# A change to a kernel

A Trainium2 kernel in raw Bass. Each change is traced through the code before it is run; then its result is given, and at the end why.

## The inputs

From the reference program:

~~~python
D_MODEL = 1024
BATCH = 1
SEQ = 256
DEPTH = 1
N_MEM = 256
EPS = 1e-5
NEG = -1e30
BIG = 1e30
N_HEADS_A = 8
N_KV_A = 2
HG_A = N_HEADS_A // N_KV_A
DH_A = 64
CMP_BLOCK = 32
CMP_STRIDE = 16
SUB_PER_CMP = CMP_BLOCK // CMP_STRIDE
SLC_BLOCK = 64
SUB_PER_SLC = SLC_BLOCK // CMP_STRIDE
N_SEL = 16
WINDOW = 512
PHI_HIDDEN = 128
Q_BLOCK = 64
N_HEADS_B = 4
DH_B = 128
CONV_K = 4
CHUNK = 64
NSA_Q = N_HEADS_A * DH_A
NSA_KV = N_KV_A * DH_A
NSA_GATES = 3 * N_HEADS_A
M_INNER = N_HEADS_B * DH_B
IN_COLS = NSA_Q + 6 * NSA_KV + NSA_GATES + 2 * M_INNER + 2 * N_HEADS_B + 2 * D_MODEL
N_HEADS_X = 4
DH_X = D_MODEL // N_HEADS_X
N_EXPERTS = 32
TOP_K = 4
D_FF = D_MODEL
SWIGLU_LIMIT = 7.0
SWIGLU_ALPHA = 1.702
MOE_BLOCK = 256
kernel_name = 'hybrid_nsa_mlstm_moe_block'
~~~

The reference program's inputs, by name, type and shape:

~~~text
x: float32 [1, 256, 1024]
mem: float32 [1, 256, 1024]
g_mix: float32 [1, 1024]
w_in: float32 [1, 1024, 4384]
pe_cmp_k: float32 [1, 32, 64]
pe_cmp_v: float32 [1, 32, 64]
w_phi1_k: float32 [1, 2048, 128]
w_phi2_k: float32 [1, 128, 64]
w_phi1_v: float32 [1, 2048, 128]
w_phi2_v: float32 [1, 128, 64]
w_conv: float32 [1, 4, 512]
b_conv: float32 [1, 512]
w_q_m: float32 [1, 4, 128, 128]
w_k_m: float32 [1, 4, 128, 128]
w_v_m: float32 [1, 4, 128, 128]
b_i: float32 [1, 4]
b_f: float32 [1, 4]
mh_gain: float32 [1, 512]
skip_m: float32 [1, 512]
w_up_a: float32 [1, 512, 1024]
w_up_b: float32 [1, 512, 1024]
w_o_mix: float32 [1, 1024, 1024]
g_x: float32 [1, 1024]
g_mem: float32 [1, 1024]
w_q_x: float32 [1, 1024, 1024]
w_k_x: float32 [1, 1024, 1024]
w_v_x: float32 [1, 1024, 1024]
w_o_x: float32 [1, 1024, 1024]
g_ffn: float32 [1, 1024]
w_router: float32 [1, 1024, 32]
b_router: float32 [1, 32]
w_gu: float32 [1, 32, 1024, 2048]
b_gu: float32 [1, 32, 2048]
w_down: float32 [1, 32, 1024, 1024]
b_down: float32 [1, 32, 1024]
g_final: float32 [1024]
~~~

## The kernel

This version passes the check below. Parts that the changes do not touch are left out, as marked.

~~~python
from contextlib import ExitStack
import concourse.bass as bass
from concourse import mybir
F32 = mybir.dt.float32
I32 = mybir.dt.int32
ALU = mybir.AluOpType
ACT = mybir.ActivationFunctionType
AX = mybir.AxisListType
P = 128
T = 256
TT = T // P
D = 1024
C = D // P
EPS = 1e-5
NEG = -1e30
HA, DA = 8, 64
PAIRS = HA // 2
CMP_BLOCK, CMP_STRIDE = 32, 16
NCMP = T // CMP_STRIDE - 1
CW = 16
HM, DM = 4, 128
HX = 4
NE, TOPK = 32, 4
SLOTS = 64
MORE = T // SLOTS - 1
NBLK = NE + T * TOPK // SLOTS - 1
BCOL = 48
# ... lines 28 to 34 left out
GW = XM0 - KW0
GCOL = GW + 2 * HM
R_MIX, R_X, R_MEM, R_FFN, R_BC, R_WC, R_GAIN, R_SKIP, R_PEK, R_PEV = 0, 8, 16, 24, 32, 36, 52, 56, 64, 96
SLOT_N = 6
SLOT_W = 4096
PIECES = ["q", "kcvs", "kwg", "xm", "phik", "phiv", "op", "ga0", "ga1", "gb0", "gb1",
          "kx0", "kx1", "vx0", "vx1", "ua", "ub", "om0", "om1", "qx0", "qx1", "ox0", "ox1"]
LAST_USE = {"q": "q1", "kcvs": "ksvs", "kwg": "if", "xm": "xm1", "phik": "cmpB", "phiv": "cmpB", "op": "op1",
# ... lines 43 to 45 left out
DMAS = {"kwg": 2, "phik": 2, "phiv": 2}
EXPERT_PIECES = ["gu0", "gu1", "gu2", "gu3", "dn0", "dn1"]
HEADS = 2
FILL = [("ga", n) for n in range(4)] + [("gb", n) for n in range(4)] + \
       [("kx", n) for n in range(4)] + [("vx", n) for n in range(4)]
def filler_names(step):
    return [f"{k}{n}" for k, n in FILL[2 * step:2 * step + 2]]
def group_order():
    g = ["gmix", "tm0", "tm1", "tm2", "tm3", "q0", "q1", "vec", "kcvc", "ksvs", "kwvw", "gn", "if", "xm0", "xm1",
         "cmpA", "cmpB", "te0", "te1", "te2", "te3", "op0", "cmpT", "op1", "cmp2", "csA", "csB", "mt"]
    for h in range(HA + 1):
# ... lines 57 to 64 left out
        if 2 <= h <= 5:
            g += [f"mb{h - 2}", f"ms{h - 2}"]
        if h >= 2 and h % 2 == 0:
            g += [f"pv{h // 2 - 1}"]
        if h < HA:
# ... lines 70 to 80 left out
BANKS = 8
ROUTING = [("rt", 4), ("slot", 5), ("pos", 7), ("cnt", 6), ("rank", 7), ("meta", 6), ("blk", 7)]
def placed_groups():
    at, uses = {}, [0] * BANKS
    for name, b in [(name, i % BANKS) for i, name in enumerate(group_order())] + ROUTING:
        at[name] = (b, uses[b])
        uses[b] += 1
    return at
AT = placed_groups()
YB = 0
GBK, UBK, XBK, ZBK = 4, 5, 6, 7
def program(nc, A, out):
    ctx = ExitStack()
    with ctx:
        def sb(name, shape, dt=F32):
            return ctx.enter_context(nc.sbuf_tensor(name, shape, dt))
        def sem(name):
            return ctx.enter_context(nc.semaphore(name))
        ps = ctx.enter_context(nc.psum_tensor("ps", [P, BANKS, 512], F32))
# ... lines 100 to 131 left out
        def small(n):
            small_at[0] += n
            assert small_at[0] <= 512
            return sm[:, small_at[0] - n:small_at[0]]
# ... lines 136 to 201 left out
        posT = r_gb[0:NE, 352:608]
        gateT = r_gb[0:NE, 608:864]
        cnt = r_gb[0:NE, 864:865]
        ovf = r_gb[0:NE, 868:868 + MORE]
        ovs = r_gb[0:NE, 872:872 + MORE]
        sel3 = r_gb[0:NE, 880:880 + MORE * 16].rearrange("p (c b) -> p c b", c=MORE)
        rank = r_gb[0:NE, 928:928 + MORE]
        blksel = r_gb[0:NE, 944:944 + BCOL]
        blkoff = r_gb[0:NE, 992:992 + BCOL]
        idx16 = r_gb[:, 1040:1056]
# ... lines 212 to 217 left out
        gate_b = r_q[:, TT * BCOL:2 * TT * BCOL].rearrange("p (t b) -> p t b", t=TT)
        iota_s = r_q[:, 256:256 + 2 * SLOTS]
        cur = r_q[0:NE, 400:400 + SLOTS]
        bgu_rows = r_ga[0:NE, :]
        bdn_rows = r_so[0:NE, :]
        gfin = r_xm[:]
        odd_slot = [[r_at[:], r_mem[:]], [r_tp[:], r_hT[:]]]
        gain_ffn = vT[:, R_FFN:R_FFN + C].unsqueeze(2).broadcast_to([P, C, SLOTS])
        xg = r_memT[:, 0:512].rearrange("p (c s) -> p c s", c=C)
        gact, uact, sig, hact = (r_memT[:, 512:1024], r_memT[:, 1024:1536], r_memT[:, 1536:2048], r_kx[:, 0:512])
        hactT = r_kx[:, 512:1024].rearrange("p (c n s) -> p c n s", c=4, n=2)
        y_slot = r_kx[:, 1024:1536]
        place = r_dm[:, 0:128].rearrange("p (t s) -> p t s", t=TT)
# ... lines 231 to 261 left out
        g_limited, sig_done, h_ready = sem("g_limited"), sem("sig_done"), sem("h_ready")
        cur_ready, ht_done, hT_ready, g_chain = sem("cur_ready"), sem("ht_done"), sem("hT_ready"), sem("g_chain")
        pt_done, scat_ready = sem("pt_done"), sem("scat_ready")
        yslot_ready, scattered = sem("yslot_ready"), sem("scattered")
        fin_sq, fin_v, fin_std = sem("fin_sq"), sem("fin_v"), sem("fin_std")
        out_ready, out_sem = sem("out_ready"), sem("out_sem")
# ... lines 268 to 274 left out
        def bank(name):
            return ps[:, AT[name][0], :]
        def drained_of(eng, name):
            b, turn = AT[name]
            eng.wait_ge(drained[b], turn + 1)
        def filled_of(eng, name):
            b, turn = AT[name]
            eng.wait_ge(filled[b], turn + 1)
        def is_block(i, n):
            return isinstance(i, int) and i == n
        def wslot(name, rows_, width):
            return ring[:, slot_of[name], 0:rows_ * width].rearrange("p (c n) -> p c n", c=rows_)
        w_in = A["w_in"][0].rearrange("(c p) n -> p c n", p=P)
        def cols(w, a, b):
            return w[0].rearrange("(c p) n -> p c n", p=P)[:, :, a:b]
# ... lines 290 to 294 left out
        def _(sp):
# ... lines 296 to 299 left out
            def piece(name):
# ... lines 301 to 305 left out
                if name == "q":
                    pairs = [(w8, w_in[:, :, Q0:Q0 + 512])]
                elif name == "kcvs":
                    pairs = [(w8, w_in[:, :, KC0:KC0 + 512])]
                elif name == "kwg":
                    w = wslot(name, C, GCOL)
                    pairs = [(w[:, :, 0:GW], w_in[:, :, KW0:XM0]), (w[:, :, GW:GCOL], w_in[:, :, IF0:GA0])]
                elif name == "xm":
                    pairs = [(w8, w_in[:, :, XM0:XM0 + 512])]
                elif name in ("phik", "phiv"):
                    w = wslot(name, CMP_BLOCK, P)
                    src = A["w_phi1_" + name[-1]][0].rearrange("(s d) n -> d s n", d=DA)
                    pairs = [(w[g * DA:(g + 1) * DA], src) for g in range(2)]
                elif name == "op":
                    pairs = [(w8, w_in[:, :, OP0:OP0 + 512])]
                elif name[:2] in ("ga", "gb"):
                    a = (GA0 if name[1] == "a" else GB0) + 512 * int(name[2])
                    pairs = [(w8, w_in[:, :, a:a + 512])]
                elif name == "ua":
                    pairs = [(wslot(name, PAIRS, D), A["w_up_a"][0].rearrange("(c p) n -> p c n", p=P))]
                elif name == "ub":
                    pairs = [(wslot(name, HM, D), A["w_up_b"][0].rearrange("(c p) n -> p c n", p=P))]
                else:
# ... lines 329 to 358 left out
            def expert_piece(e, j):
                name = EXPERT_PIECES[j]
                s = eslot[name]
                if j < 4:
                    dst, src = ring[:, s].rearrange("p (k n) -> p k n", k=2), gu_dram[e, j]
                else:
                    dst, src = ring[:, s].rearrange("p (k n) -> p k n", k=4), dn_dram[e, j - 4]
                sp.dma_start(dst, src).then_inc(loaded[s], 16)
            def first_block(part):
                for j in part:
                    filled_of(sp, LAST_USE[PIECES[len(PIECES) + j - SLOT_N]])
                    expert_piece(0, j)
            def odd_half(e, j, k):
                sp.dma_start(odd_slot[j][k], gu_dram[e, j][:, k]).then_inc(odd_loaded[j], 16)
            def odd_heads(p):
                for j in range(HEADS):
                    sp.wait_ge(odd_freed[j], p)
                    for k in range(2):
                        odd_half(p * 2 + 1, j, k)
            def even_heads(p):
                for j in range(HEADS):
                    sp.wait_ge(freed[eslot[EXPERT_PIECES[j]]], p)
                    expert_piece(p * 2, j)
            def others(i):
                for j in range(HEADS, 6):
                    sp.wait_ge(freed[eslot[EXPERT_PIECES[j]]], i)
                    expert_piece(i, j)
# ... lines 386 to 407 left out
            with sp.If(nblk > NE):
                with sp.Fori(NE, nblk) as i:
                    e = sp.value_load(cnt_i[0:1, bass.ds(i - (NE - 1), 1)], min_val=0, max_val=NE - 1)
                    for j in range(6):
                        sp.wait_ge(freed[eslot[EXPERT_PIECES[j]]], i - NE // 2 if j < HEADS else i)
# ... lines 413 to 418 left out
        def _(pool):
            count = [0]
            def link(ins):
                count[0] += 1
                ins.then_inc(p_chain, 1)
                pool.wait_ge(p_chain, count[0])
# ... lines 425 to 449 left out
            pool.dma_start(bgu_rows, A["b_gu"][0]).then_inc(late_loaded, 16)
            pool.dma_start(bdn_rows, A["b_down"][0]).then_inc(late_loaded, 16)
            pool.dma_start(gfin, A["g_final"].rearrange("(a d) -> a d", a=1).partition_broadcast(P))\
                .then_inc(gfin_loaded, 16)
# ... lines 454 to 457 left out
            pool.iota(eidx, pattern=[[0, 2]], base=0, channel_multiplier=1, allow_small_or_imprecise_dtypes=True)
            pool.iota(iota_s, pattern=[[0, 2], [1, SLOTS]], base=0, channel_multiplier=0, allow_small_or_imprecise_dtypes=True)
            link(pool.memset(blksel, 0.0))
            pool.memset(blkoff, 0.0)
            pool.affine_select(out=blksel[:, 0:NE], in_=blksel[:, 0:NE], compare_op=ALU.not_equal, fill=1.0,
                               base=0, pattern=[[-1, NE]], channel_multiplier=1)
            pool.affine_select(out=strict, in_=ones[:], compare_op=ALU.is_gt, fill=0.0, base=0,
                               pattern=[[1, T]], channel_multiplier=-1).then_inc(consts, 1)
        @block.scalar
        def _(act):
            count = [0]
            def link(ins):
                count[0] += 1
                ins.then_inc(a_chain, 1)
                act.wait_ge(a_chain, count[0])
            def squares(n, name, src):
                for t in range(TT):
                    nc.scalar.activation(junk[name][:, t * D:(t + 1) * D], src[:, t], ACT.Square,
                                         accum_out=ss[:, 2 * n + t:2 * n + t + 1]).then_inc(sq_done, 1)
                act.wait_ge(msq_ready, n + 1)
                nc.scalar.activation(std[:, 2 * n:2 * n + 2], msq[:, 2 * n:2 * n + 2], ACT.Sqrt).then_inc(std_ready, 1)
            def gained(name, dst, g0, n):
                filled_of(act, name)
                b, _ = AT[name]
                for j in range(2):
                    last = nc.scalar.activation(dst[:, 2 * n + j], bank(name)[:, j * T:(j + 1) * T], ACT.Copy,
                                                scale=vT[:, g0 + 2 * n + j:g0 + 2 * n + j + 1])
                last.then_inc(drained[b], 1)
            def copy(name, dst, src, func=ACT.Copy, **kw):
                filled_of(act, name)
                nc.scalar.activation(dst, src, func, **kw).then_inc(drained[AT[name][0]], 1)
            def square_root_table():
                nc.scalar.activation(warm, warm, ACT.Sqrt)
# ... lines 491 to 529 left out
            def filler(name):
                kind, n = name[:2], int(name[2])
                if kind == "ga":
                    copy(name, sga[:, 2 * n:2 * n + 2], bank(name).rearrange("p (c t) -> p c t", c=2),
                         ACT.Exp, scale=-1.0)
                elif kind == "gb":
                    copy(name, sgb[:, 2 * n:2 * n + 2], bank(name).rearrange("p (c t) -> p c t", c=2),
                         ACT.Exp, scale=-1.0)
                elif kind == "kx":
                    copy(name, kx[:, 2 * n:2 * n + 2], bank(name).rearrange("p (c t) -> p c t", c=2))
            for h in range(HA + 1):
# ... lines 541 to 570 left out
                if h == 7:
                    act.wait_ge(var_ready, 1)
                    nc.scalar.activation(hst, lnm, ACT.Sqrt).then_inc(lstd_ready, 1)
                if h >= 2 and h % 2 == 0:
                    c = h // 2 - 1
                    copy(f"pv{c}", yaT[:, c], bank(f"pv{c}")[:, 0:T])
# ... lines 577 to 585 left out
            def cross_exp(h):
                act.wait_ge(cx_max, h + 1)
                for t in range(TT):
                    j = 2 * (h % 2) + t
                    last = nc.scalar.activation(px[h // 2][:, j], bank(f"sx{h}")[:, t * T:(t + 1) * T], ACT.Exp,
                                                bias=nmaxx[:, 2 * h + t:2 * h + t + 1], scale=rs16[:, t:t + 1],
                                                accum_out=rsumx[:, 2 * h + t:2 * h + t + 1])
                last.then_inc(drained[AT[f"sx{h}"][0]], 1)
            def cross_scale(h):
                act.wait_ge(cx_inv, h + 1)
                for t in range(TT):
                    j = 2 * (h % 2) + t
                    last = nc.scalar.activation(px[h // 2][:, j], px[h // 2][:, j], ACT.Copy,
                                                scale=rinvx[:, 2 * h + t:2 * h + t + 1])
                last.then_inc(cx_prob, 1)
            def cross_out(h):
                copy(f"ox{h}", oxT[:, 2 * h:2 * h + 2], bank(f"ox{h}").rearrange("p (c t) -> p c t", c=2))
# ... lines 603 to 622 left out
            def block_steps(i):
                act.wait_ge(g_limited, i + 1)
                nc.scalar.activation(sig, gact, ACT.Sigmoid, scale=1.702).then_inc(sig_done, 1)
                act.wait_ge(pt_done, i + 1)
                nc.scalar.activation(scat, ps[:, GBK, 0:T], ACT.Copy).then_inc(scat_ready, 1)
                act.wait_ge(freed[eslot["dn1"]], i + 1)
                nc.scalar.activation(y_slot, ps[:, ZBK, :], ACT.Copy).then_inc(yslot_ready, 1)
            block_steps(0)
            drained_of(act, "meta")
# ... lines 632 to 636 left out
            for t in range(TT):
                nc.scalar.activation(r_hT[:, t * D:(t + 1) * D],
                                     ps[:, YB + 2 * t:YB + 2 * t + 2, :].rearrange("p b n -> p (b n)"), ACT.Square,
                                     accum_out=ss[:, t:t + 1]).then_inc(fin_sq, 1)
            act.wait_ge(fin_v, 1)
            nc.scalar.activation(std[:, 0:2], msq[:, 0:2], ACT.Sqrt).then_inc(fin_std, 1)
        @block.tensor
        def _(pe):
            mm = nc.tensor.matmul
            def begin(name):
                b, turn = AT[name]
                if turn:
                    pe.wait_ge(drained[b], turn)
                return ps[:, b, :]
            def end(name, ins):
                ins.then_inc(filled[AT[name][0]], 1)
            def weights(name):
                pe.wait_ge(loaded[slot_of[name]], need[name])
            def transpose4(name, src, n):
                o = begin(name)
                for j in range(2):
                    for t in range(TT):
                        last = nc.tensor.transpose(o[:, j * T + t * P:j * T + t * P + P],
                                                   src[:, t, (2 * n + j) * P:(2 * n + j + 1) * P], ident[:])
                end(name, last)
            def feature_group(name, ws, src, kk=C, ready=None):
                o = begin(name)
                for j, w in enumerate(ws):
                    for k in range(kk):
                        if ready and j == 0:
                            ready(k)
                        last = mm(o[:, j * T:(j + 1) * T], w(k), src[:, k, :], start=(k == 0), stop=(k == kk - 1))
                return last
            def token_part(o, w, n, src, t, ready=None):
                for k in range(C):
                    if ready:
                        ready(k)
                    last = mm(o, src[:, k, t * P:(t + 1) * P], w[:, k, 0:n], start=(k == 0), stop=(k == C - 1))
                return last
            def stationary(w, j):
                return lambda k: w[:, k, j * P:(j + 1) * P]
            def chunks_of(prefix):
                return lambda k: drained_of(pe, f"{prefix}{k // 2}")
            pe.wait_ge(consts, 1)
            pe.wait_ge(gmix_loaded, 16)
# ... lines 682 to 724 left out
            for s in range(CMP_BLOCK):
                for g in range(2):
                    for kind in range(2):
                        a = 32 * (2 * g + kind)
                        last = mm(oo[g][a:a + NCMP, 0:P], blocks[g * DA:(g + 1) * DA, kind, s],
                                  (wk, wv)[kind][g * DA:(g + 1) * DA, s], start=(s == 0), stop=(s == CMP_BLOCK - 1))
                        if s == CMP_BLOCK - 1 and kind == 1:
                            end(("cmpA", "cmpB")[g], last)
            pe.wait_ge(xs_ready, 4)
# ... lines 734 to 789 left out
            for h in range(HA + 1):
# ... lines 791 to 833 left out
                if 3 <= h <= 6:
# ... lines 835 to 840 left out
                    mm(o[:, 0:DM + 1], dm[:, b, 0, 0:P], mv[:, 0, m, 0:DM + 1], start=True, stop=True)
                    mm(o[:, T:T + DM + 1], dm[:, b, 0, P:T], mv[:, 0, m, 0:DM + 1], start=True, stop=False)
                    last = mm(o[:, T:T + DM + 1], dm[:, b, 1, 0:P], mv[:, 1, m, 0:DM + 1], start=False, stop=True)
                    end(f"mn{m}", last)
                if 2 <= h <= 5:
                    m = h - 2
                    drained_of(pe, f"mq{m}")
                    o = begin(f"mb{m}")
                    end(f"mb{m}", mm(o[:, 0:T], ident[0:HM, m:m + 1].broadcast_to([HM, P]), mrow,
                                     start=True, stop=True))
                    o = begin(f"ms{m}")
                    mm(o[:, 0:T], mqk[:, m, 1, 0:P], mqk[:, m, 0], start=True, stop=True)
                    last = mm(o[:, T:T + P], mqk[:, m, 1, P:T], mqk[:, m, 0, P:T], start=True, stop=True)
                    end(f"ms{m}", last)
                if h >= 2 and h % 2 == 0:
                    c = h // 2 - 1
                    o = begin(f"pv{c}")
# ... lines 858 to 862 left out
                    for b in range(2):
                        for half in range(2):
                            mm(o[half * DA:(half + 1) * DA, 0:T], vsvw[:, b, 0, vg], pT[:, half, 0, b * T:(b + 1) * T],
                               start=(b == 0), stop=False)
                    for b in range(2):
                        for half in range(2):
                            mm(o[half * DA:(half + 1) * DA, P:T], vsvw[:, b, 1, vg],
                               pT[:, half, 1, b * P:(b + 1) * P], start=False, stop=False)
                    for half in range(2):
                        last = mm(o[half * DA:(half + 1) * DA, 0:T], vc[0:NCMP, g],
                                  pT[0:NCMP, half, 1, T:2 * T], start=False, stop=True)
                    end(f"pv{c}", last)
                if h < HA:
# ... lines 876 to 894 left out
            def token_group(prefix, piece_name, src, n, t, ready):
                weights(f"{piece_name}{n}")
                name = f"{prefix}{n}_{t}"
                end(name, token_part(begin(name), wslot(f"{piece_name}{n}", C, 512), 512, src, t, ready))
            def project_and_turn(prefix, piece_name, src, turned, ready):
# ... lines 900 to 910 left out
                transpose4(f"{turned}3", x_tok, 3)
            project_and_turn("om", "om", sga, "tx", lambda k: pe.wait_ge(merged_ready, k // 2 + 1))
            def cross_query(n):
                weights(f"qx{n // 2}")
                w = wslot(f"qx{n // 2}", C, 512)
                j = 2 * (n % 2)
                end(f"qx{n}", feature_group(f"qx{n}", [stationary(w, j), stationary(w, j + 1)], hT,
                                            ready=chunks_of("tx")))
            def cross_scores(h):
                drained_of(pe, f"qx{h}")
                o = begin(f"sx{h}")
                for t in range(TT):
                    for k in range(2):
                        last = mm(o[:, t * T:(t + 1) * T], qx[:, 2 * h + k, t * P:(t + 1) * P], kx[:, 2 * h + k],
                                  start=(k == 0), stop=(k == 1))
                end(f"sx{h}", last)
            def cross_turn(h):
                pe.wait_ge(cx_prob, h + 1)
                o = begin(f"pt{h}")
                for mt in range(2):
                    for t in range(TT):
                        last = nc.tensor.transpose(o[:, mt * T + t * P:mt * T + t * P + P],
                                                   px[h // 2][:, 2 * (h % 2) + t, mt * P:(mt + 1) * P], ident[:])
                end(f"pt{h}", last)
            def cross_values(h):
                drained_of(pe, f"pt{h}")
                o = begin(f"ox{h}")
                for k in range(2):
                    for mt in range(2):
                        last = mm(o[:, k * T:(k + 1) * T], vx[:, mt, (2 * h + k) * P:(2 * h + k + 1) * P],
                                  pxT[:, h % 2, mt], start=(mt == 0), stop=(mt == 1))
                end(f"ox{h}", last)
# ... lines 943 to 964 left out
            for t in range(TT):
                for n in range(2):
                    b = YB + 2 * t + n
                    drained_of(pe, [name for name in AT if AT[name][0] == b][-1])
                    mm(ps[:, b, :], ident[:], x_tok[:, t, n * 512:(n + 1) * 512], start=True, stop=False,
                       skip_group_check=True)
            pe.wait_ge(r_gate, 1)
            pe.wait_ge(consts, 2)
            o = begin("slot")
            mm(o[:, 0:NE], strict[:, 0:P], mask[:, 0], start=True, stop=True)
            mm(o[:, NE:2 * NE], strict[:, P:T], mask[:, 0], start=True, stop=False)
            end("slot", mm(o[:, NE:2 * NE], strict[:, 0:P], mask[:, 1], start=False, stop=True))
            def gather(i):
                pe.wait_ge(place_ready, i + 1)
                for c in range(C):
                    for t in range(TT):
                        last = mm(ps[:, XBK, c * SLOTS:(c + 1) * SLOTS], x_tok[:, t, c * P:(c + 1) * P],
                                  place[:, t], start=(t == 0), stop=(t == 1))
                last.then_inc(gathered, 1)
            def scatter():
                for t in range(TT):
                    for n in range(2):
                        half = slice(n * SLOTS, (n + 1) * SLOTS)
                        last = mm(ps[:, YB + 2 * t + n, :], scat[half, t * P:(t + 1) * P], y_slot[half, :],
                                  start=False, stop=False, skip_group_check=True)
                last.then_inc(scattered, 1)
            def halves(bk, stationary_, moving, start, stop):
                for n in range(2):
                    last = mm(ps[n * SLOTS:(n + 1) * SLOTS, bk, :], stationary_, moving(n), start=start, stop=stop,
                              skip_group_check=True)
                return last
            def slots_by_expert():
                o = begin("pos")
                mm(o[0:NE, 0:T], mask[:, 0], strict, start=True, stop=False)
                mm(o[0:NE, P:T], mask[:, 1], strict[:, 0:P], start=False, stop=True)
                for t in range(TT):
                    last = mm(o[0:NE, T + t * P:T + t * P + P], mask[:, t], ident[:], start=True, stop=True)
                end("pos", last)
            def gates_and_counts():
                pe.wait_ge(xg_ready, 1)
                o = begin("cnt")
                for t in range(TT):
                    mm(o[0:NE, t * P:(t + 1) * P], gate[:, t], ident[:], start=True, stop=True)
                for t in range(TT):
                    last = mm(o[0:NE, T:T + 1], mask[:, t], ones[:, 0:1], start=(t == 0), stop=(t == 1))
                end("cnt", last)
            def further_ranks():
                pe.wait_ge(r_ovf, 1)
                o = begin("rank")
                mm(o[0:NE, 0:MORE], strict[0:NE, 0:NE], ovf, start=True, stop=False)
                end("rank", mm(o[0:NE, 0:MORE], ones[0:NE, 0:NE], ovs, start=False, stop=True))
            def further_tables():
                pe.wait_ge(r_sel, 1)
                o = begin("meta")
                mm(o[0:1, 0:16], eidx[0:NE, 0:1], blksel[:, more], start=True, stop=True)
                end("meta", mm(o[0:1, 16:16 + MORE], ones[0:NE, 0:1], ovf, start=True, stop=True))
                o = begin("blk")
                for t in range(TT):
                    mm(o[:, t * 16:(t + 1) * 16], posT[:, t * P:(t + 1) * P], blksel[:, more], start=True, stop=False)
                    mm(o[:, t * 16:(t + 1) * 16], ones[0:NE, 0:P], blkoff[:, more], start=False, stop=True)
                    last = mm(o[:, (2 + t) * 16:(3 + t) * 16], gateT[:, t * P:(t + 1) * P], blksel[:, more],
                              start=True, stop=True)
                end("blk", last)
            def piece_rows(j, uses, odd):
                if odd and j < HEADS:
                    pe.wait_ge(odd_loaded[j], uses * 32 + 32)
                    return lambda k, a: odd_slot[j][k][:, a:a + 512]
                s = eslot[EXPERT_PIECES[j]]
                pe.wait_ge(loaded[s], uses * 16 + (16 * dmas[s] + 16))
                w = ring[:, s].rearrange("p (k n) -> p k n", k=2 if j < 4 else 4)
                return lambda k, a: w[:, k, a:a + 512]
            def expert_block(i, heads_used, odd=False):
                pe.wait_ge(cur_ready, i + 1)
                for b in range(2):
                    halves(GBK + b, cur, lambda n: bgu_rows[:, b * D + n * 512:b * D + n * 512 + 512], True, False)
                if is_block(i, 0):
                    slots_by_expert()
                pe.wait_ge(xg_ready, i + 1)
                for j in range(4):
                    w = piece_rows(j, heads_used if j < HEADS else i, odd)
                    for k in range(2):
                        kk = 2 * j + k
                        for b in range(2):
                            last = halves(GBK + b, xg[:, kk], lambda n: w(k, b * D + n * 512), False, kk == 7)
                    last.then_inc(odd_freed[j] if odd and j < HEADS else freed[eslot[EXPERT_PIECES[j]]], 1)
                    if is_block(i, 0) and j < 3:
                        (gates_and_counts, further_ranks, further_tables)[j]()
                if is_block(i, 0):
                    drained_of(pe, "blk")
                    drained_of(pe, "meta")
                else:
                    pe.wait_ge(scat_ready, i)
                    pe.wait_ge(yslot_ready, i)
                    scatter()
                pe.wait_ge(h_ready, i + 1)
                for c in range(4):
                    last = nc.tensor.transpose(ps[:, ZBK, c * P:(c + 1) * P], hact[:, c * P:(c + 1) * P], ident[:])
                last.then_inc(ht_done, 1)
                pe.wait_ge(placeg_ready, i + 1)
                for t in range(TT):
                    last = nc.tensor.transpose(ps[:, GBK, t * P:(t + 1) * P], placeg[:, t], ident[:])
                last.then_inc(pt_done, 1)
                gather(i + 1)
                pe.wait_ge(hT_ready, i + 1)
                halves(ZBK, cur, lambda n: bdn_rows[:, n * 512:n * 512 + 512], True, False)
                for j in range(2):
                    w = piece_rows(4 + j, i, odd)
                    for k in range(4):
                        last = halves(ZBK, hactT[:, k, j], lambda n: w(k, n * 512), False, j == 1 and k == 3)
                    last.then_inc(freed[eslot[EXPERT_PIECES[4 + j]]], 1)
            drained_of(pe, "rt")
            drained_of(pe, "slot")
            gather(0)
            pe.wait_ge(late_loaded, 32)
            expert_block(0, 0)
            expert_block(1, 0, odd=True)
            with pe.Fori(1, NE // 2) as p:
                expert_block(p * 2, p)
                expert_block(p * 2 + 1, p, odd=True)
            nblk = pe.value_load(cnt_i[0:1, 0:1], min_val=NE, max_val=NBLK)
            with pe.If(nblk > NE):
                with pe.Fori(NE, nblk) as i:
                    expert_block(i, i - NE // 2)
            pe.wait_ge(yslot_ready, nblk)
            pe.wait_ge(scat_ready, nblk)
            scatter()
        @block.vector
        def _(dve):
            count = [0]
            V = nc.vector
            def link(ins):
                count[0] += 1
                ins.then_inc(v_chain, 1)
                dve.wait_ge(v_chain, count[0])
            def drain(name, ins):
                ins.then_inc(drained[AT[name][0]], 1)
            def norm(n, src, dst):
                dve.wait_ge(sq_done, 2 * n + 2)
                V.tensor_scalar(msq[:, 2 * n:2 * n + 2], ss[:, 2 * n:2 * n + 2], 1.0 / D, EPS, ALU.mult, ALU.add)\
                    .then_inc(msq_ready, 1)
                dve.wait_ge(std_ready, n + 1)
                link(V.reciprocal(rstd[:, 2 * n:2 * n + 2], std[:, 2 * n:2 * n + 2]))
                for t in range(TT if dst is not None else 0):
                    V.tensor_scalar(dst[:, t], src[:, t], rstd[:, 2 * n + t:2 * n + t + 1], None, ALU.mult)\
                        .then_inc(xs_ready, 1)
            def gained(name, dst, g0, n):
                filled_of(dve, name)
                g = vT[:, g0 + 2 * n:g0 + 2 * n + 2].unsqueeze(2).broadcast_to([P, 2, T])
                drain(name, V.tensor_tensor(dst[:, 2 * n:2 * n + 2],
                                            bank(name).rearrange("p (c t) -> p c t", c=2), g, ALU.mult))
            def col(r):
                return vT[:, r:r + 1]
            dve.wait_ge(consts, 1)
            filled_of(dve, "gmix")
            drain("gmix", V.tensor_copy(vT[:, 0:C], bank("gmix")[:, 0:C]))
            norm(0, x_tok, xs)
            drained_of(dve, "gmix")
            gained("tm1", hT, R_MIX, 1)
            gained("tm3", hT, R_MIX, 3)
            dve.wait_ge(mem_loaded, 32)
            norm(1, mem_tok, mem_tok)
            filled_of(dve, "vec")
            drain("vec", V.tensor_copy(vT[:, C:P], bank("vec")[:, C:P]))
            drained_of(dve, "vec")
            filled_of(dve, "ksvs")
            for half in range(2):
                for g in range(2):
                    V.tensor_copy(kskw[half * DA:(half + 1) * DA, 0, g], bank("ksvs")[g * DA:(g + 1) * DA, 0:T])
            drain("ksvs", V.tensor_copy(vsvw[:, 0], bank("ksvs")[:, T:2 * T].rearrange("p (t e) -> p t e", t=TT)))
            drained_of(dve, "kcvc")
            for kind, r in ((0, R_PEK), (1, R_PEV)):
                sub = kcvc[:, kind].rearrange("p (j s) -> p s j", s=CMP_STRIDE)
                for half in range(2):
                    s0 = half * CMP_STRIDE
                    pe_b = vT[:, r + s0:r + s0 + CMP_STRIDE].unsqueeze(2).broadcast_to([P, CMP_STRIDE, NCMP])
                    last = V.tensor_tensor(blocks[:, kind, s0:s0 + CMP_STRIDE], sub[:, :, half:half + NCMP], pe_b,
                                           ALU.add)
# ... lines 1142 to 1204 left out
            for g in range(2):
                name = ("csA", "csB")[g]
                filled_of(dve, name)
                for t in range(TT):
                    s = bank(name)[:, t * PAIRS * CW:(t + 1) * PAIRS * CW].rearrange("p (c j) -> p c j", j=CW)
                    m = rmaskc[:, t, 0:NCMP].unsqueeze(1).broadcast_to([P, PAIRS, NCMP])
                    last = V.scalar_tensor_tensor(out=pcmp[:, t].rearrange("p (c e) j -> p c e j", e=2)[:, :, g, 0:NCMP],
                                                  in0=s[:, :, 0:NCMP], scalar=float(DA) ** -0.5, in1=m,
# ... lines 1213 to 1217 left out
            link(V.tensor_reduce(cst, valid, AX.X, ALU.max))
            V.tensor_tensor(valid, valid, cst.unsqueeze(2).broadcast_to([P, TT * HA, NCMP]), ALU.subtract)\
                .then_inc(cm_in, 1)
            dve.wait_ge(cm_e, 1)
            link(V.tensor_reduce(cst, valid, AX.X, ALU.add))
            link(V.reciprocal(cst, cst))
            link(V.tensor_tensor(cst.rearrange("p (t h) -> p t h", t=TT), cst.rearrange("p (t h) -> p t h", t=TT),
                                 gates[:, :, :, 0], ALU.mult))
            link(V.tensor_tensor(valid, valid, cst.unsqueeze(2).broadcast_to([P, TT * HA, NCMP]), ALU.mult))
            for t in range(TT):
                last = V.tensor_tensor(pcmp[:, t, :, 0:NCMP], pcmp[:, t, :, 0:NCMP],
                                       mmaskc[:, t, 0:NCMP].unsqueeze(1).broadcast_to([P, HA, NCMP]), ALU.mult)
            last.then_inc(cm_done, 1)
            filled_of(dve, "mt")
# ... lines 1232 to 1237 left out
            def filler(name):
                kind, n = name[:2], int(name[2])
                if kind == "vx":
                    filled_of(dve, name)
                    drain(name, V.tensor_copy(vx[:, n % 2, (n // 2) * 512:(n // 2) * 512 + 512], bank(name)))
            def sigmoid_rest(r):
                link(V.tensor_scalar(r[:], r[:], 1.0, None, ALU.add))
                link(V.reciprocal(r[:], r[:]))
            for h in range(HA + 1):
# ... lines 1247 to 1251 left out
                if h < HA:
                    for t in range(TT):
                        name, n = f"sc{h}_{t}", P * (t + 1)
                        filled_of(dve, name)
                        m = causal[:, T - n:T].unsqueeze(1).broadcast_to([P, 2, n])
                        drain(name, V.scalar_tensor_tensor(
                            out=pr[:, t, :, 0:n], in0=bank(name)[:, 0:2 * n].rearrange("p (b n) -> p b n", b=2),
# ... lines 1259 to 1289 left out
                if 2 <= h <= 5:
# ... lines 1291 to 1302 left out
                    link(V.tensor_tensor(dm[:, m % 2, :, 0:P], dm[:, m % 2, :, 0:P],
                                         upper[:].unsqueeze(1).broadcast_to([P, 2, P]), ALU.mult))
                    flat = r_dm[:, (m % 2) * 512:(m % 2) * 512 + 384]
                    drain(name, V.tensor_tensor(flat, flat, bank(name)[:, 0:384], ALU.mult))
                if h == 6:
# ... lines 1308 to 1310 left out
                    h3 = hs[:].rearrange("p t h e -> p (t h) e")
                    link(V.tensor_tensor(h3, h3, hsum.unsqueeze(2).broadcast_to([P, TT * HM, DM]), ALU.subtract))
                    sq = r_xm[:].rearrange("p (h e) -> p h e", e=DM)
                    link(V.tensor_tensor(sq, h3, h3, ALU.mult))
# ... lines 1315 to 1318 left out
                if h == 7:
                    dve.wait_ge(lstd_ready, 1)
                    link(V.reciprocal(hst, hst))
                    V.tensor_tensor(h3, h3, hst.unsqueeze(2).broadcast_to([P, TT * HM, DM]), ALU.mult)\
                        .then_inc(hn_ready, 1)
                if h == 4:
# ... lines 1325 to 1349 left out
            def residual(prefix):
                for n in range(2):
                    for t in range(TT):
                        name = f"{prefix}{n}_{t}"
                        filled_of(dve, name)
                        xv = x_tok[:, t, n * 512:(n + 1) * 512]
                        drain(name, V.tensor_tensor(xv, bank(name), xv, ALU.add))
                for n in range(4):
                    drained_of(dve, f"{prefix}{n // 2}_{n % 2}")
# ... lines 1359 to 1364 left out
            def cross_max(h):
                name = f"sx{h}"
                j = slice(2 * h, 2 * h + 2)
                filled_of(dve, name)
                link(V.tensor_reduce(nmaxx[:, j], bank(name).rearrange("p (t m) -> p t m", t=TT), AX.X, ALU.max,
                                     negate=True))
                V.tensor_tensor(nmaxx[:, j], nmaxx[:, j], rs16, ALU.mult).then_inc(cx_max, 1)
            def cross_inv(h):
                drained_of(dve, f"sx{h}")
                V.reciprocal(rinvx[:, 2 * h:2 * h + 2], rsumx[:, 2 * h:2 * h + 2]).then_inc(cx_inv, 1)
            def cross_turned(h):
                filled_of(dve, f"pt{h}")
                drain(f"pt{h}", V.tensor_copy(pxT[:, h % 2], bank(f"pt{h}").rearrange("p (m t) -> p m t", m=2)))
            cross_max(0)
            cross_inv(0)
            cross_max(1)
            cross_inv(1)
            cross_max(2)
            cross_inv(2)
            cross_turned(0)
            cross_max(3)
            cross_inv(3)
            for h in range(1, HX):
                if h >= 2:
                    filled_of(dve, f"ox{h - 2}")
                cross_turned(h)
            residual("ro")
            for n in range(4):
                gained(f"tf{n}", hT, R_FFN, n)
            norm(3, None, None)
            dve.wait_ge(consts, 2)
            filled_of(dve, "rt")
            for t in range(TT):
                last = V.scalar_tensor_tensor(out=lg[:, t], in0=bank("rt")[:, t * NE:(t + 1) * NE],
                                              scalar=rstd[:, 6 + t:7 + t], in1=brow, op0=ALU.mult, op1=ALU.add)
            drain("rt", last)
            drained_of(dve, "rt")
            for t in range(TT):
                last = V.max(top[:, t], lg[:, t])
            link(last)
            V.tensor_scalar(negtop.unsqueeze(2), top[:, :, 0:1], -1.0, None, ALU.mult).then_inc(r_top, 1)
            for t in range(TT):
                V.tensor_scalar(lge[:, t], lg[:, t], top[:, t, 3:4], None, ALU.is_equal)
                last = V.tensor_scalar(gate[:, t], lg[:, t], top[:, t, 3:4], None, ALU.is_gt)
            link(last)
            for t in range(TT):
                V.tensor_tensor_scan(lgm[:, t], ones[:, 0:NE], lge[:, t], 0.0, ALU.mult, ALU.add)
                last = V.tensor_reduce(gsum[:, t:t + 1], gate[:, t], AX.X, ALU.add)
            link(last)
            link(V.tensor_scalar(gsum[:, 0:2], gsum[:, 0:2], -1.0, float(TOPK), ALU.mult, ALU.add))
            for t in range(TT):
                last = V.scalar_tensor_tensor(out=lge[:, t], in0=lgm[:, t], scalar=gsum[:, t:t + 1], in1=lge[:, t],
                                              op0=ALU.is_le, op1=ALU.mult)
            link(last)
            link(V.tensor_tensor(mask, gate, lge, ALU.add))
            dve.wait_ge(r_exp, 1)
            link(V.tensor_tensor(gexp, gexp, mask, ALU.mult))
            link(V.tensor_reduce(gsum[:, 0:2], gexp, AX.X, ALU.add))
            link(V.reciprocal(gsum[:, 2:4], gsum[:, 0:2]))
            V.tensor_tensor(gate, gexp, gsum[:, 2:4].unsqueeze(2).broadcast_to([P, TT, NE]), ALU.mult)\
                .then_inc(r_gate, 1)
            dve.wait_ge(r_gate, 1)
            V.tensor_copy(gate_b[:, :, 0:NE], gate)
            filled_of(dve, "slot")
            own = pos_b[:, :, 0:NE]
            link(V.scalar_tensor_tensor(out=own, in0=bank("slot")[:, 0:2 * NE].rearrange("p (t e) -> p t e", t=TT),
                                        scalar=1024.0, in1=mask, op0=ALU.add, op1=ALU.mult))
            drain("slot", V.tensor_scalar(own, own, -1024.0, None, ALU.add))
            drained_of(dve, "slot")
            def find_slots(i):
                for t in range(TT):
                    last = V.tensor_scalar(place[:, t], iota_s[:, 0:SLOTS], pos_b[:, t, bass.ds(i, 1)],
                                           rstd[:, 6 + t:7 + t], ALU.is_equal, ALU.mult)
                last.then_inc(place_ready, 1)
            def take_tokens(i):
                dve.wait_ge(gathered, i + 1)
                V.tensor_tensor(xg, ps[:, XBK, :].rearrange("p (c s) -> p c s", c=C), gain_ffn, ALU.mult)\
                    .then_inc(xg_ready, 1)
            def further_blocks():
                filled_of(dve, "pos")
                link(V.tensor_copy(mT, bank("pos")[0:NE, T:2 * T]))
                link(V.scalar_tensor_tensor(out=posT, in0=bank("pos")[0:NE, 0:T], scalar=1024.0, in1=mT, op0=ALU.add,
                                            op1=ALU.mult))
                drain("pos", V.tensor_scalar(posT, posT, -1024.0, None, ALU.add))
                filled_of(dve, "cnt")
                V.tensor_copy(gateT, bank("cnt")[0:NE, 0:T])
                drain("cnt", V.tensor_copy(cnt, bank("cnt")[0:NE, T:T + 1]))
                drained_of(dve, "cnt")
                for c in range(MORE):
                    last = V.tensor_scalar(ovf[:, c:c + 1], cnt, float(SLOTS * (c + 1)), None, ALU.is_gt)
                link(last)
                link(V.memset(ovs, 0.0))
                link(V.tensor_copy(ovs[:, 1:2], ovf[:, 0:1]))
                V.tensor_tensor(ovs[:, 2:3], ovf[:, 0:1], ovf[:, 1:2], ALU.add).then_inc(r_ovf, 1)
                filled_of(dve, "rank")
                drain("rank", V.tensor_copy(rank, bank("rank")[0:NE, 0:MORE]))
                drained_of(dve, "rank")
                for c in range(MORE):
                    last = V.tensor_scalar(sel3[:, c], idx16[0:NE], rank[:, c:c + 1], ovf[:, c:c + 1], ALU.is_equal, ALU.mult)
                link(last)
                link(V.tensor_tensor(blksel[:, more], sel3[:, 0], sel3[:, 1], ALU.add))
                link(V.tensor_tensor(blksel[:, more], blksel[:, more], sel3[:, 2], ALU.add))
                link(V.tensor_scalar(blkoff[:, more], sel3[:, 0], -float(SLOTS), None, ALU.mult))
                link(V.scalar_tensor_tensor(out=blkoff[:, more], in0=sel3[:, 1], scalar=-float(2 * SLOTS),
                                            in1=blkoff[:, more], op0=ALU.mult, op1=ALU.add))
                V.scalar_tensor_tensor(out=blkoff[:, more], in0=sel3[:, 2], scalar=-float(3 * SLOTS),
                                       in1=blkoff[:, more], op0=ALU.mult, op1=ALU.add).then_inc(r_sel, 1)
                filled_of(dve, "meta")
                link(V.tensor_copy(metas[:, 1:17], bank("meta")[0:1, 0:16]))
                link(V.tensor_reduce(metas[:, 0:1], bank("meta")[0:1, 16:16 + MORE], AX.X, ALU.add))
                link(V.tensor_scalar(metas[:, 0:1], metas[:, 0:1], float(NE), None, ALU.add))
                drain("meta", V.tensor_copy(cnt_i[:, 0:17], metas[:, 0:17]))
                filled_of(dve, "blk")
                V.tensor_copy(pos_b[:, :, more], bank("blk")[:, 0:32].rearrange("p (t b) -> p t b", t=TT))
                drain("blk", V.tensor_copy(gate_b[:, :, more], bank("blk")[:, 32:64].rearrange("p (t b) -> p t b", t=TT)))
            def block_steps(i):
                if not is_block(i, 0):
                    dve.wait_ge(yslot_ready, i)
                V.tensor_copy(cur, blksel[:, bass.ds(i, 1)].broadcast_to([NE, SLOTS])).then_inc(cur_ready, 1)
                if not is_block(i, 0):
                    dve.wait_ge(scat_ready, i)
                for t in range(TT):
                    last = V.tensor_scalar(placeg[:, t], iota_s, pos_b[:, t, bass.ds(i, 1)],
                                           gate_b[:, t, bass.ds(i, 1)], ALU.is_equal, ALU.mult)
                last.then_inc(placeg_ready, 1)
                if is_block(i, 0):
                    take_tokens(0)
                find_slots(i + 1)
                if is_block(i, 0):
                    further_blocks()
                dve.wait_ge(freed[eslot["gu3"]], i + 1)
                V.tensor_scalar(gact, ps[:, GBK, :], 7.0, None, ALU.min).then_inc(g_limited, 1)
                V.tensor_scalar(uact, ps[:, UBK, :], -7.0, 7.0, ALU.max, ALU.min).then_inc(g_chain, 1)
                dve.wait_ge(g_limited, i + 1)
                dve.wait_ge(g_chain, i * 2 + 1)
                V.scalar_tensor_tensor(out=uact, in0=uact, scalar=1.0, in1=gact, op0=ALU.add, op1=ALU.mult)\
                    .then_inc(g_chain, 1)
                dve.wait_ge(g_chain, i * 2 + 2)
                dve.wait_ge(sig_done, i + 1)
                V.tensor_tensor(hact, uact, sig, ALU.mult).then_inc(h_ready, 1)
                dve.wait_ge(ht_done, i + 1)
                V.tensor_copy(hactT.rearrange("p c n s -> p (c n s)"), ps[:, ZBK, :]).then_inc(hT_ready, 1)
                take_tokens(i + 1)
            find_slots(0)
            block_steps(0)
            nblk = dve.value_load(cnt_i[0:1, 0:1], min_val=NE, max_val=NBLK)
            with dve.Fori(1, nblk) as i:
                block_steps(i)
            dve.wait_ge(fin_sq, 2)
            dve.wait_ge(gfin_loaded, 16)
            V.tensor_scalar(msq[:, 0:2], ss[:, 0:2], 1.0 / D, EPS, ALU.mult, ALU.add).then_inc(fin_v, 1)
            dve.wait_ge(fin_std, 1)
            V.reciprocal(rstd[:, 0:2], std[:, 0:2]).then_inc(fin_v, 1)
            dve.wait_ge(fin_v, 2)
            for t in range(TT):
                V.scalar_tensor_tensor(out=x_tok[:, t], in0=ps[:, YB + 2 * t:YB + 2 * t + 2, :]
                                       .rearrange("p b n -> p (b n)"), scalar=rstd[:, t:t + 1], in1=gfin,
                                       op0=ALU.mult, op1=ALU.mult).then_inc(out_ready, 1)
_INS = ["x", "mem", "g_mix", "w_in", "pe_cmp_k", "pe_cmp_v", "w_phi1_k", "w_phi2_k", "w_phi1_v", "w_phi2_v",
        "w_conv", "b_conv", "w_q_m", "w_k_m", "w_v_m", "b_i", "b_f", "mh_gain", "skip_m", "w_up_a", "w_up_b",
        "w_o_mix", "g_x", "g_mem", "w_q_x", "w_k_x", "w_v_x", "w_o_x", "g_ffn", "w_router", "b_router",
        "w_gu", "b_gu", "w_down", "b_down", "g_final"]
def kernel(**inputs):
    import numpy as _np
    import concourse.bacc as _bacc
    from concourse import mybir as _mybir
    from concourse.bass_utils import run_bass_kernel_spmd as _run
    nc = _bacc.Bacc("TRN2", target_bir_lowering=False, num_devices=1)
    arrays, args = {}, {}
    for name in _INS:
        a = _np.ascontiguousarray(inputs[name])
        arrays[f"in_{name}_dram"] = a
        args[name] = nc.dram_tensor(f"in_{name}_dram", a.shape, _mybir.dt.from_np(a.dtype), kind="ExternalInput").ap()
    out = nc.dram_tensor("out_0_dram", (1, T, D), F32, kind="ExternalOutput").ap()
    program(nc, args, out)
    r = _run(nc, [arrays], core_ids=[0])
    return r.results[0]["out_0_dram"]
~~~

## The check

Each version is built for the chip and then run in the instruction-level simulator with its race detector on. The run must end, and the outputs must be finite and agree with the reference within bounds. A version can fail by a data race, a semaphore race, a deadlock, NaN or inf, wrong values, a read of memory that it has not written, or a refusal by the build. The simulator fills memory that was never written with NaN and refuses most reads of bytes that still belong to an earlier tile.

## Change 1, to the kernel above

~~~diff
--- before.py
+++ after.py
@@ -1025,6 +1025,12 @@
                     last = mm(o[:, (2 + t) * 16:(3 + t) * 16], gateT[:, t * P:(t + 1) * P], blksel[:, more],
                               start=True, stop=True)
                 end("blk", last)
+            def down_biases():
+                drained_of(pe, "cnt")
+                for t in range(TT):
+                    for n in range(2):
+                        mm(ps[:, YB + 2 * t + n, :], gateT[:, t * P:(t + 1) * P], bdn_rows[:, n * 512:(n + 1) * 512],
+                           start=False, stop=False, skip_group_check=True)
             def piece_rows(j, uses, odd):
                 if odd and j < HEADS:
                     pe.wait_ge(odd_loaded[j], uses * 32 + 32)
@@ -1034,11 +1040,11 @@
                 w = ring[:, s].rearrange("p (k n) -> p k n", k=2 if j < 4 else 4)
                 return lambda k, a: w[:, k, a:a + 512]
             def expert_block(i, heads_used, odd=False):
+                if not is_block(i, 0):
+                    pe.wait_ge(scat_ready, i)
                 pe.wait_ge(cur_ready, i + 1)
                 for b in range(2):
                     halves(GBK + b, cur, lambda n: bgu_rows[:, b * D + n * 512:b * D + n * 512 + 512], True, False)
-                if is_block(i, 0):
-                    slots_by_expert()
                 pe.wait_ge(xg_ready, i + 1)
                 for j in range(4):
                     w = piece_rows(j, heads_used if j < HEADS else i, odd)
@@ -1047,13 +1053,19 @@
                         for b in range(2):
                             last = halves(GBK + b, xg[:, kk], lambda n: w(k, b * D + n * 512), False, kk == 7)
                     last.then_inc(odd_freed[j] if odd and j < HEADS else freed[eslot[EXPERT_PIECES[j]]], 1)
-                    if is_block(i, 0) and j < 3:
-                        (gates_and_counts, further_ranks, further_tables)[j]()
+                    if is_block(i, 0) and j == 0:
+                        slots_by_expert()
+                        gates_and_counts()
+                    elif is_block(i, 0) and j == 1:
+                        further_ranks()
+                    elif is_block(i, 0) and j == 2:
+                        further_tables()
                 if is_block(i, 0):
                     drained_of(pe, "blk")
                     drained_of(pe, "meta")
                 else:
-                    pe.wait_ge(scat_ready, i)
+                    if is_block(i, 1):
+                        down_biases()
                     pe.wait_ge(yslot_ready, i)
                     scatter()
                 pe.wait_ge(h_ready, i + 1)
@@ -1066,11 +1078,11 @@
                 last.then_inc(pt_done, 1)
                 gather(i + 1)
                 pe.wait_ge(hT_ready, i + 1)
-                halves(ZBK, cur, lambda n: bdn_rows[:, n * 512:n * 512 + 512], True, False)
                 for j in range(2):
                     w = piece_rows(4 + j, i, odd)
                     for k in range(4):
-                        last = halves(ZBK, hactT[:, k, j], lambda n: w(k, n * 512), False, j == 1 and k == 3)
+                        last = halves(ZBK, hactT[:, k, j], lambda n: w(k, n * 512), j == 0 and k == 0,
+                                      j == 1 and k == 3)
                     last.then_inc(freed[eslot[EXPERT_PIECES[4 + j]]], 1)
             drained_of(pe, "rt")
             drained_of(pe, "slot")
@@ -1431,6 +1443,8 @@
                                         scalar=1024.0, in1=mask, op0=ALU.add, op1=ALU.mult))
             drain("slot", V.tensor_scalar(own, own, -1024.0, None, ALU.add))
             drained_of(dve, "slot")
+            def pick_expert(i):
+                V.tensor_copy(cur, blksel[:, bass.ds(i, 1)].broadcast_to([NE, SLOTS])).then_inc(cur_ready, 1)
             def find_slots(i):
                 for t in range(TT):
                     last = V.tensor_scalar(place[:, t], iota_s[:, 0:SLOTS], pos_b[:, t, bass.ds(i, 1)],
@@ -1479,9 +1493,6 @@
                 drain("blk", V.tensor_copy(gate_b[:, :, more], bank("blk")[:, 32:64].rearrange("p (t b) -> p t b", t=TT)))
             def block_steps(i):
                 if not is_block(i, 0):
-                    dve.wait_ge(yslot_ready, i)
-                V.tensor_copy(cur, blksel[:, bass.ds(i, 1)].broadcast_to([NE, SLOTS])).then_inc(cur_ready, 1)
-                if not is_block(i, 0):
                     dve.wait_ge(scat_ready, i)
                 for t in range(TT):
                     last = V.tensor_scalar(placeg[:, t], iota_s, pos_b[:, t, bass.ds(i, 1)],
@@ -1502,10 +1513,12 @@
                 dve.wait_ge(g_chain, i * 2 + 2)
                 dve.wait_ge(sig_done, i + 1)
                 V.tensor_tensor(hact, uact, sig, ALU.mult).then_inc(h_ready, 1)
+                pick_expert(i + 1)
                 dve.wait_ge(ht_done, i + 1)
                 V.tensor_copy(hactT.rearrange("p c n s -> p (c n s)"), ps[:, ZBK, :]).then_inc(hT_ready, 1)
                 take_tokens(i + 1)
             find_slots(0)
+            pick_expert(0)
             block_steps(0)
             nblk = dve.value_load(cnt_i[0:1, 0:1], min_val=NE, max_val=NBLK)
             with dve.Fori(1, nblk) as i:
~~~

### Trace

1. Hunks in order.
 - `down_biases()` is new on TensorE: it waits on `drained` for "cnt", then issues four matmuls `gateT` x `bdn_rows` that accumulate into banks 0-3 (`YB + 2 * t + n`).
 - The top of `expert_block` gains `scat_ready >= i` for every block but block 0, and `slots_by_expert()` leaves the place before the `xg_ready` wait.
 - Block 0 now calls `slots_by_expert` and `gates_and_counts` after j=0, `further_ranks` after j=1, `further_tables` after j=2.
 - The later `scat_ready` wait goes; block 1 calls `down_biases()` before its `yslot_ready` wait.
 - The bias matmul into `ZBK` goes; the first down matmul now carries `start`.
 - `pick_expert(i)` is new on VectorE (writes `cur`, increments `cur_ready`). The start of `block_steps` loses that copy and the `yslot_ready` wait.
 - `pick_expert(i + 1)` runs after `hact`; `pick_expert(0)` runs before `block_steps(0)`.

2. `gateT` and `bdn_rows` for the new matmuls. `gateT` is `r_gb[0:NE, 608:864]`, written by `V.tensor_copy(gateT, bank("cnt")[0:NE, 0:T])`, just before `drain("cnt", V.tensor_copy(cnt, ...))`. Could PE read it early? VectorE's queue is strict FIFO by the Trainium skill's PSUM page, but that copy carries no increment itself. More than that closes it: block 0 on PE also passed `drained_of(pe, "blk")`, whose increment comes after the `dve.wait_ge`s of the whole `further_blocks` chain, and `further_tables` already read `gateT` after `r_sel`. `bdn_rows` is covered by `pe.wait_ge(late_loaded, 32)`. The bytes 608:864 do not meet `cnt` (864), `ovf` (868) or `posT` (352:608).

3. Shapes: stationary [32, 128], moving [32, 512], both starting at partition 0, output [128, 512], which is one bank. Both operands are in SBUF. Legal.

4. Does `start=False` accumulate? Banks 0-3 were opened by `mm(ps[:, b, :], ident[:], x_tok[...], start=True, stop=False, ...)`, full 128 partitions and 512 columns, so every bit is set. No other printed group opens those banks afterward: ROUTING uses banks 4-7. The matmul adds to x.

5. Is the value the same? Formerly `ZBK` began with the expert's bias row on each slot, and the scatter multiplied each slot by the gate placed in `placeg`. A token's result thus contained sum over its experts of gate times bias. The new term is sum over e of gate[token, e] * bdn[e], with `gateT` made by `mm(o[0:NE, t * P:(t + 1) * P], gate[:, t], ident[:])`, which is gate transposed. `gate` is zero off the mask, since `gexp` is multiplied by `mask`. Slots 0..63 and three further blocks of 64 cover all 256 tokens an expert can own. Slots with no token have a zero gate. The sums agree.

6. How often does it run? `is_block(i, 1)` needs a Python int 1. `expert_block(1, 0, odd=True)` gives it; in the Fori the index is no int. It runs exactly once, before the first scatter, with no increment to `scattered`.

7. Row tiles: the bias matmul uses 32 rows at 0, and the scatter of half 1 uses rows 64-127 into banks 1 and 3. The skill's PSUM page reports collisions for different row tiles of one tiling mode. These two have different row heights (32 against 64). In addition, `halves` already follows 32-row `cur` matmuls with 128-row ones in one bank. The page reports no error for that mixture, so a small doubt stays, with nothing that makes it a fault.

8. `ZBK` with its bias gone. First call: j=0, k=0, start=True for n=0 (partitions 0-63) and n=1 (64-127). The halves touch separate quadrants, so neither clears the other's bits. The last is j=1, k=3 with stop. Is the old content still being read? `pe.wait_ge(hT_ready, i + 1)` follows the copy into `hactT`. Each output is overwritten, then accumulated by seven more.

9. `cur` counts. `pick_expert(0)` gives 1; block 0 gives 2; block i gives i+2. PE in block 0 needs 1, in block 1 needs 2, in block 31 needs 32, given during DVE's block 30. Each is met by exactly the right write. Only VectorE increments.

10. Overwriting `cur` in block i, after `hact`: who still reads the old value? PE reads it in the four bias matmuls of `GBK`/`UBK` only, the `ZBK` reader being removed. DVE has passed `freed[eslot["gu3"]] >= i + 1`, incremented by the last matmul of j=3, for odd blocks too since j=3 is not below HEADS. Matmuls complete in program order by the TensorE page, so the readers have ended.

11. Index of the last trip: i = nblk - 1 <= 46, so `pick_expert` reads column at most 47; `BCOL` is 48, and `blksel` was zeroed whole before its further columns were written. `pick_expert(0)` follows `dve.wait_ge(consts, 2)`, as the former copy did in effectively the same place.

12. `GBK` in block i: ACT reads it for `scat` of block i-1. The old order ran through `yslot_ready` and `cur_ready`; now `pe.wait_ge(scat_ready, i)` stands ahead of the first `halves`. The increments come from the copy itself, in order. VectorE's reads of `GBK` and `UBK` precede `hact`, through `g_limited` and `g_chain` waits, and `cur_ready >= i + 1` is incremented after it. Both banks are free.

13. What else did DVE's removed `yslot_ready` wait order? `hactT`: DVE rewrites it after `ht_done >= i + 1`, which PE issues after the down matmuls of block i-1. `placeg`: `scat_ready >= i` remains. `place`: `find_slots(i + 1)` follows `take_tokens(i)`, which waited on `gathered >= i + 1`. `hact`: its transpose ended by `ht_done` of block i-1. `y_slot` is ACT's alone to write; PE's `yslot_ready` wait still precedes the scatter and the transposes into `ZBK`.

14. Does ACT overwrite `scat` or `y_slot` under PE's scatter? ACT's block i waits `pt_done >= i + 1`, which PE issues after `scatter()` for block i-1. Ordered.

15. Deadlock in block 0: PE waits `xg_ready` 1, which DVE gives after `gathered` 1 from `gather(0)`, with no need of "pos". PE then does j=0, "pos" in bank 7 and "cnt" in bank 6 (`xg_ready` frees it). DVE drains both, raises `r_ovf`, PE does j=1 and "rank", DVE gives `r_sel`, PE "meta" and "blk". No cycle. In block i, `scat_ready >= i` needs `pt_done >= i`, issued in PE's block i-1. No cycle either.

16. Left-out lines: ACT's waits before the final Square (632-636) are unseen; the number of `scattered` increments is unchanged.

17. Forecast: no fault was found. The riskiest new access is the earlier overwrite of `cur` while its block runs, closed by `dve.wait_ge(freed[eslot["gu3"]], i + 1)` together with the removal of the `ZBK` bias. The bank 4 rewrite is closed by the moved `scat_ready` wait. The version is expected to pass.

Verdict before the run: it passes the check (chance of passing: 91 in 100).

### Result

The version passed the check.

## Why change 1 passed

A near version failed with a data race:

~~~text
PsumBankConflict: PSUM bank conflict (core 0): PE WRITE(ps) and the earlier Activation READ(ps) both use PSUM bank 4, partitions 0-31, and nothing orders them: the earlier instruction is Activation instruction #170 and engine PE is only synchronized with Activation instructions through #169.
Prior Instruction I-689 : ACT Activation wait:S[pt_done]>=1 out=[dt.float32@r_dm_set+384:[[1024, 128], [1, 256]]] in=[dt.float32@ps_set+2048:[[4096, 128], [1, 256]], 0, 1, 0] func=ActivationFunctionType.Copy  update:S[scat_ready]++1
[cut]
~~~

From that version to this one:

~~~diff
--- before.py
+++ after.py
@@ -1041,4 +1041,6 @@
                 return lambda k, a: w[:, k, a:a + 512]
             def expert_block(i, heads_used, odd=False):
+                if not is_block(i, 0):
+                    pe.wait_ge(scat_ready, i)
                 pe.wait_ge(cur_ready, i + 1)
                 for b in range(2):
@@ -1065,5 +1067,4 @@
                     if is_block(i, 1):
                         down_biases()
-                    pe.wait_ge(scat_ready, i)
                     pe.wait_ge(yslot_ready, i)
                     scatter()
~~~

The riskiest place is `GBK` (bank 4) at the top of `expert_block`. In block i the first `halves(GBK + b, cur, ..., True, False)` overwrites the bank from which ACT copies block i-1's transposed placement: `nc.scalar.activation(scat, ps[:, GBK, 0:T], ACT.Copy)`, incrementing `scat_ready`.

The old code ordered the pair indirectly: VectorE waited `yslot_ready >= i` before writing `cur`, and ACT issues the `scat` copy ahead of the `y_slot` copy. With `pick_expert(i + 1)` right after `hact`, `cur_ready` can arrive before ACT has made that copy. So `pe.wait_ge(scat_ready, i)` must stand ahead of `halves`, and here it does.

The near version kept the wait after the gate matmuls. Its message names `Activation I-689`, waiting `pt_done>=1`, reading `ps_set+2048` (4 x 512, bank 4) and updating `scat_ready`: block 0's copy. The PE side is cut; it is likely block 1's first bias matmul.

The rule that two engines must not touch one bank and quadrant unordered comes from the message, and the PSUM page of the Trainium skill agrees.

Overwriting `cur` early is safe because its `ZBK` reader is gone and `dve.wait_ge(freed[eslot["gu3"]], i + 1)` follows its `GBK`/`UBK` readers.

The trace in hindsight. Step 12 decided it: it names ACT's read of `GBK`, the lost route through `yslot_ready` and `cur_ready`, and the moved `scat_ready` wait; the near version's message confirms that hazard. Steps 9 and 10 closed the early rewrite of `cur`, and step 5 the moved bias term, which the value check bears out.

Step 4 leaned on `group_order`, partly left out, and step 16 on unseen ACT lines; the clean run settles both for the simulator. Step 7's doubt, 32-row and 64-row matmuls into one bank, is met by the simulator without complaint; on a chip it is not run.

To carry over. When a producer's signal is moved earlier, list every ordering that the old signal carried by way of the waits ahead of it, and check that each PSUM bank restarted by the consumer is still ordered after its last reader, directly or through another signal, before the first write.
